# A change to a kernel

A Trainium2 kernel in raw Bass for eight cores. Each change is traced through the code before it is run; then its result is given, and at the end why.

## The inputs

From the reference program:

~~~python
D_MODEL = 1024
BATCH = 16
SEQ = 256
DEPTH = 1
DEC_BATCH = 2
DEC_SEQ = 1024
PAST_LEN = 512
GRID_W = 64
GLA_HEADS = 4
GLA_DK = 64
GLA_DV = 128
GLA_QK = GLA_HEADS * GLA_DK
GLA_WIDTH = GLA_HEADS * GLA_DV
GLA_GATE_RANK = 16
GLA_GATE_TEMP = 16.0
GLA_CHUNK = 64
DIFF_HEADS = 4
DIFF_DH = 64
DIFF_DV = 2 * DIFF_DH
DIFF_QK = DIFF_HEADS * 2 * DIFF_DH
DIFF_WIDTH = DIFF_HEADS * DIFF_DV
MIX_WIDTH = GLA_WIDTH + DIFF_WIDTH
ROPE_PAIRS = DIFF_DH // 4
ROPE_BASE = 10000.0
Q_BLOCK = 128
EPS = 1e-6
PROJ_SIZES = (GLA_QK, GLA_QK, GLA_WIDTH, GLA_GATE_RANK, GLA_GATE_RANK, DIFF_QK, DIFF_QK, DIFF_WIDTH, MIX_WIDTH)
PROJ_WIDTH = 3616
def setup_inputs(seed: int = 0) -> dict:
    key = jax.random.key(seed)
    ks = jax.random.split(key, 19)
    def nrm(k, shape, s):
        return s * jax.random.normal(k, shape, jnp.float32)
    return {
        'x_prompt': nrm(ks[0], (BATCH, SEQ, D_MODEL), 1.0),
        'x_sample': nrm(ks[1], (DEC_BATCH, DEC_SEQ, D_MODEL), 1.0),
        'cache_diff_k': nrm(ks[2], (DEC_BATCH, DEPTH, PAST_LEN, DIFF_HEADS, 2, DIFF_DH), 1.0),
        'cache_diff_v': nrm(ks[3], (DEC_BATCH, DEPTH, PAST_LEN, DIFF_HEADS, DIFF_DV), 1.0),
        'state_gla_fwd': nrm(ks[4], (DEC_BATCH, DEPTH, GLA_HEADS, GLA_DK, GLA_DV), 1.0),
        'state_gla_bwd': nrm(ks[5], (DEC_BATCH, DEPTH, GLA_HEADS, GLA_DK, GLA_DV), 1.0),
        'c': nrm(ks[6], (DEC_BATCH, D_MODEL), 1.0),
        'c_ctx': nrm(ks[7], (D_MODEL,), 1.0),
        'norm_gain': 1.0 + nrm(ks[8], (DEPTH, D_MODEL), 0.02),
        'w_mod': nrm(ks[9], (DEPTH, D_MODEL, 3 * D_MODEL), D_MODEL ** -0.5),
        'b_mod': nrm(ks[10], (DEPTH, 3 * D_MODEL), 0.02),
        'w_in': nrm(ks[11], (DEPTH, D_MODEL, PROJ_WIDTH), D_MODEL ** -0.5),
        'w_gla_alpha': nrm(ks[12], (DEPTH, 2, GLA_GATE_RANK, GLA_QK), GLA_GATE_RANK ** -0.5),
        'b_gla_alpha': 1.0 + nrm(ks[13], (DEPTH, 2, GLA_QK), 0.5),
        'diff_lambda': nrm(ks[14], (DEPTH, 4, DIFF_DH), 0.1),
        'gla_head_gain': 1.0 + nrm(ks[15], (DEPTH, GLA_DV), 0.02),
        'diff_head_gain': 1.0 + nrm(ks[16], (DEPTH, DIFF_DV), 0.02),
        'w_out': nrm(ks[17], (DEPTH, MIX_WIDTH, D_MODEL), MIX_WIDTH ** -0.5),
        'final_gain': 1.0 + nrm(ks[18], (D_MODEL,), 0.02),
    }
~~~

## The kernel

This version passes the check below. Parts that the changes do not touch are left out, as marked.

~~~python
import math
from contextlib import ExitStack
import numpy as np
import concourse.bass as bass
import concourse.mybir as mybir
from concourse.bass_utils import run_bass_kernel_spmd
F32 = mybir.dt.float32
BF16 = mybir.dt.bfloat16
AF = mybir.ActivationFunctionType
ALU = mybir.AluOpType
AX = mybir.AxisListType
N_CORES = 8
D = 1024
EPS = 1e-6
NTOK = 1536
NTILE = 12
PROJ = 3616
LAM_INIT = 0.2
SCALE_GLA = 0.125
SCALE_ATT = 0.125
C_LF01, C_LB01, C_LF16, C_LB16, C_MSF16, C_MSB16, C_ID, C_R, C_ONES, C_ONES16 = [i * 128 for i in range(10)]
C_TM = 10 * 128
NCONST = 10 * 128 + 4
M_DIR, M_DIR16, M_LR, M_SAME = 0, 6, 12, 16
NMASK = 16 + 3 * 128
SAME = {(0, 1): 0, (0, 2): 1, (1, 2): 2}
ARENA_BYTES = 207 * 1024
class Region:
    def __init__(self, arena, base, end):
        self.arena, self.base, self.cur, self.end = arena, base, base, end
# ... lines 31 to 43 left out
class Eng:
    def __init__(self, e, own):
        self.e, self.own, self.n, self.passed = e, own, 0, {}
    def wait_ge(self, sem, value):
        if value > self.passed.get(sem.name, 0):
            self.e.wait_ge(sem, value)
            self.passed[sem.name] = value
    def step(self, ins):
        ins.then_inc(self.own, 1)
        self.n += 1
        return self.n
def spread(main, side, lead=0):
    o, done = [], 0
    for n, it in enumerate(main):
        o += it
        if n >= lead:
            want = len(side) * (n - lead + 1) // (len(main) - lead)
            for s in side[done:want]:
                o += s
            done = want
    return o
def attention_steps():
    jobs = [(ci, h, p) for ci in range(3) for h in range(4) for p in range(1 if ci < 2 else 6)]
    steps = [[("qk",) + jobs[0], ("qk",) + jobs[1]]]
    for n, job in enumerate(jobs):
        st = [("qk",) + jobs[n + 2]] if n + 2 < len(jobs) else []
        st.append(("av",) + job)
        if job[2] == (0 if job[0] < 2 else 5):
            st.append(("ap",) + job[:2])
        steps.append(st)
    return steps
def work_order():
    o = []
    o += [("sq", 0), ("st", 0), ("rs", 0), ("xn", 0)] + [("md", nb) for nb in range(3)]
    o += [("sq", 1), ("st", 1), ("rs", 1), ("xn", 1), ("md", 3), ("mt",), ("h", 0), ("h", 1)]
    main = [("gq", 0, 0), ("gq", 1, 0)] + [("ab", T) for T in range(4)] + [("gq", 0, 1), ("gq", 1, 1)]
    main += [("ab", T) for T in range(4, 8)] + [("gv", T) for T in range(8)]
    main += [("ab", T) for T in range(8, 12)] + [("gv", T) for T in range(8, 12)]
    late = {("gv", 1): [("sq", 2)], ("gv", 3): [("st", 2), ("rs", 2), ("xn", 2)], ("gv", 5): [("h", 2)]}
    for T in range(12):
        after = main[main.index(("ab", T)) + 2]
        if T < 6:
            late.setdefault(after, []).insert(0, ("tr", T))
        if T % 2:
            late.setdefault(after, []).insert(0, ("lr", T // 2))
    for it in main:
        o += [it] + late.get(it, [])
    main, pend = [], []
    for h in range(4):
        main.append([("dq", h), ("rx", "q", h, 1)] + pend)
        pend = [("rr", "q", h, 1)]
    for h in range(4):
        main.append([("dk", h), ] + pend + [("rx", "k", h, 0), ("rx", "k", h, 1)])
        pend = []
        main.append([("dp", h), ("rr", "k", h, 0), ("rr", "k", h, 1)])
    side = [[("gz", u)] for u in (6, 7, 8, 0, 1)] + [[("gw", 8)], [("gz", 2)], [("gw", 7)], [("gz", 3)], [("gw", 6)], [("od",)],
            [("gz", 4)], [("gw", 0)], [("gz", 5)], [("gw", 1)], [("gw", 2)], [("gw", 3)], [("gw", 4)], [("gw", 5)]]
    o += spread(main, side)
    main = [[("G", 0, T)] for T in range(6)] + [[("dv", T)] for T in (8, 0, 9, 1, 10, 2, 11, 3, 4, 5, 6, 7)]
    main += [[("G", 1, T)] for T in range(6)]
    def post(T, half):
        return [[("hs", T, half)], [("hs", T + 1, half)], [("hp", T, half)], [("hp", T + 1, half)], [("ot", T, half)], [("ot", T + 1, half)]]
    steps = attention_steps()
    side = [[it] for it in (("gc", 0), ("gd", 0), ("gc", 1), ("oA",), ("ga", 0), ("gA", 0), ("gc", 2), ("ga", 1), ("gc", 3), ("gd", 1), ("go", 0),
                            ("ga", 2), ("gA", 1), ("hs", 0, 0), ("gc", 4), ("hs", 1, 0), ("ga", 3), ("hp", 0, 0), ("gc", 5), ("gd", 2), ("hp", 1, 0),
                            ("go", 1), ("gA", 2), ("ot", 0, 0), ("ga", 4), ("hs", 2, 0))]
    side += [steps[0], [("ot", 1, 0)], [("hs", 3, 0)], [("ga", 5)], [("hp", 2, 0)], steps[1], [("hp", 3, 0)], [("go", 2)], steps[2],
             [("ot", 2, 0)], [("hs", 4, 0)], steps[3], [("ot", 3, 0)], [("hs", 5, 0)], steps[4], [("hp", 4, 0)], steps[5], [("hp", 5, 0)], steps[6],
             [("ot", 4, 0)], steps[7], [("ot", 5, 0)], steps[8]]
    o += spread(main, side, 1)
    o += [("mr", 4), ("mr", 5)] + [("gb", i, nb) for i in range(2) for nb in range(2)]
    ends = post(0, 1) + [[("op", 0)], [("op", 1)], [("fs", 0)], [("fs", 1)], [("fn", 0)], [("fn", 1)]]
    ends += post(2, 1) + [[("op", 2)], [("op", 3)], [("fs", 2)], [("fs", 3)], [("fn", 2)], [("fn", 3)]]
    rest = steps[9:]
    for h in range(3):
        n = 6 * h + 6
        rest[n] = rest[n] + [("hs", "s", h)]
        rest[n + 1] = rest[n + 1] + [("hp", "s", h)]
        rest[n + 3] = rest[n + 3] + [("ot", "s", h)]
    o += spread(rest, ends)
    o += [("op", 4), ("op", 5), ("hs", "s", 3), ("hp", "s", 3), ("ot", "s", 3)]
    o += [("oq", 4), ("oq", 5), ("fs", 4), ("fs", 5), ("fn", 4), ("fn", 5)]
    return o
def evacuator(it):
    k = it[0]
    if k in ("rs", "gz", "gw", "gc", "gd", "od", "gb", "ot", "qk", "dv"):
        return "A"
    if k in ("ab", "gv", "gq", "tr", "dp"):
        return "A" if it[1] % 2 else "D"
    return "D"
NBANKS = {"st": 1, "mr": 1, "md": 1, "gq": 1, "ab": 1, "tr": 1, "lr": 1, "gv": 1, "dq": 2, "rr": 1, "gb": 1, "dk": 2, "dp": 1,
          "dv": 1, "G": 1, "gz": 1, "gw": 1, "gc": 1, "gd": 1, "od": 1, "gA": 2, "oA": 2, "ga": 2, "go": 2, "ot": 1, "qk": 2, "av": 2, "op": 2}
def build_program():
    nc = bass.Bass("TRN2", target_bir_lowering=False)
    def din(name, shape):
        return nc.dram_tensor(name, list(shape), F32, kind="ExternalInput").ap()
    def dout(name, shape):
        return nc.dram_tensor(name, list(shape), F32, kind="ExternalOutput").ap()
    xT_d = din("xT", [8, 128, NTOK])
    xtm_d = din("xtm", [768, D])
    cvT_d = din("cvT", [128, 8, 2])
    gainT_d = din("gainT", [128, 8])
# ... lines 146 to 169 left out
    with es:
        sems = {}
        def sem(name):
            if name not in sems:
                sems[name] = es.enter_context(nc.semaphore(name))
            return sems[name]
        P, A, V, G_, S_ = [Eng(e, sem("own_" + n)) for n, e in
                           (("pe", nc.tensor), ("act", nc.scalar), ("dve", nc.vector), ("pool", nc.gpsimd), ("sp", nc.sync))]
        ORDER = work_order()
        WHERE = {it: n for n, it in enumerate(ORDER)}
        NTH = {}
        BANKS, BEFORE, EV = {}, {}, {}
        count = {}
        held = {}
        def last_read(it):
            k = it[0]
            if k == "st":
                return WHERE[("rs", it[1])]
            if k in ("dq", "dk"):
                return WHERE[("rx", k[1], it[1], 1)]
            if k == "go":
                return WHERE[("hp", 2 * it[1] + 1, 0)]
            if k == "av":
                return WHERE[("ap",) + it[1:3]]
            if k == "md":
                return WHERE[("mt",)]
            if k == "op" and it[1] >= 4:
                return WHERE[("oq", it[1])]
            return WHERE[it]
        def free_banks(it):
            sets = [(b,) for b in range(8)] if NBANKS[it[0]] == 1 else [(b, b + 1) for b in (0, 2, 4, 6)]
            age = {c: max(last_read(held[b]) if b in held else -1 for b in c) for c in sets}
            c = min(sets, key=lambda c_: age[c_])
            if age[c] >= WHERE[it]:
                raise RuntimeError("no bank for %s" % (it,))
            return list(c)
        for it in ORDER:
            k = it[0]
            count[k] = count.get(k, 0) + 1
# ... lines 209 to 212 left out
            if k in NBANKS:
                if k == "av" and it[3] > 0:
                    BANKS[it], BEFORE[it] = BANKS[it[:3] + (0,)], []
                elif k == "md" and it[1] > 0:
                    BANKS[it], BEFORE[it] = BANKS[("md", 0)], []
                else:
# ... lines 219 to 222 left out
        for it in ORDER:
            k = it[0]
            if k == "st":
                EV[it] = EV[("rs", it[1])]
            if k == "av":
                EV[it] = EV[("ap",) + it[1:3]]
            if k in ("dq", "dk"):
                EV[it] = EV[("rx", k[1], it[1], 1)]
            if k == "go":
                EV[it] = EV[("hp", 2 * it[1] + 1, 0)]
            if k == "md":
                EV[it] = EV[("mt",)]
            if k == "op" and it[1] >= 4:
                EV[it] = EV[("oq", it[1])]
        MM = {it: (sem("mm_" + it[0]), NTH[it]) for it in ORDER if it[0] in NBANKS}
        psum = nc.alloc_psum_tensor("psb", [128, 8, 512], F32)
        banks = [psum[:, i, :] for i in range(8)]
        def psb(it, i=0):
            return banks[BANKS[it][i]]
        def psb2(it):
            return psum[:, BANKS[it][0]:BANKS[it][0] + 2, :]
        arena = nc.alloc_sbuf_tensor("arena", [128, ARENA_BYTES], mybir.dt.uint8)
# ... lines 245 to 271 left out
        def zone(n):
            r = Region(arena, z0.cur, z0.cur + n)
            z0.cur += n
            if z0.cur > ARENA_BYTES:
                raise RuntimeError("arena too small by %d" % (z0.cur - ARENA_BYTES))
            return r
        def again(z, skip=0):
            return Region(arena, z.base + skip, z.end)
# ... lines 280 to 295 left out
        woutb = t.take([128, 8, D], BF16)
# ... lines 297 to 312 left out
        E = [t.take([128, 2, 512], BF16) for _ in range(4)]
        t = again(z5, 9 * 1024)
        od2 = t.take([128, 2, 4, 128], F32)
        xt = [t.take([128, D], F32) for _ in range(2)]
# ... lines 317 to 330 left out
        oT1 = t.take([128, 6, 4, 128], BF16)
# ... lines 332 to 343 left out
        EB = [t.take([128, 2, 256], F32) for _ in range(2)]
# ... lines 345 to 368 left out
        H_ACT = [(0, 3, 6), (0, 1, 2, 3, 4, 5), (0, 1, 2, 3, 4, 5)]
        H_DONE = [(3, 5), (9, 7), (15, 9)]
        def h_chunk(e, blk, kc):
            if kc in H_ACT[blk]:
                e.wait_ge(sem("hA"), (H_DONE[blk - 1][0] if blk else 0) + H_ACT[blk].index(kc) + 1)
            else:
                e.wait_ge(sem("hD"), (H_DONE[blk - 1][1] if blk else 0) + [c_ for c_ in range(8) if c_ not in H_ACT[blk]].index(kc) + 1)
        def h_done(e, blk):
            e.wait_ge(sem("hA"), H_DONE[blk][0])
            e.wait_ge(sem("hD"), H_DONE[blk][1])
        OWN = [(0, 512), (512, 256)]
        SAMPLE = [(512, 512), (1024, 512)]
        PROMPTS = [(0, 512)]
        xT_v = xT_d.rearrange("k p t -> p k t")
        WJOBS = [("win", 512), ("win", 1056), ("win", 1568), ("win", 2592), ("win", 2080), ("win", 3104), ("mod", 4), ("mod", 5)]
        WAT = {j: i for i, j in enumerate(WJOBS)}
        def wslot(job):
            i = WAT[job]
            return wbuf[i % 3], sem("d_w%d" % (i % 3)), 16 * (i // 3 + 1)
        def last(kind, *start):
            return [it for it in ORDER if it[:1 + len(start)] == (kind,) + start][-1]
        WLAST = [last("gv"), last("dq"), last("dp"), last("G", 0), last("dv"), last("G", 1), last("mr"), last("mr")]
        WLAST[2] = max(last("dp"), last("dk"), key=lambda it: WHERE[it])
        JOBS = [it for it in ORDER if it[0] == "qk"]
        RX = [it for it in ORDER if it[0] == "rx"]
        POSTS = [it[1:] for it in ORDER if it[0] == "hs"]
        OPS = [it for it in ORDER if it[0] == "op" and it[1] < 4 or it[0] == "oq"]
        ONO = {it[1]: i + 1 for i, it in enumerate(OPS)}
        PNO = {p: i for i, p in enumerate(POSTS)}
        STORES = [it for it in ORDER if it[0] in ("dp", "dv") and it[1] < 4]
        SNO = {it: i for i, it in enumerate(STORES)}
        FIRST, FIRST_MID, SECOND, SECOND_MID = range(4)
        def gla_buffers_free(e):
            e.wait_ge(sem("ropeadd"), 12)
            e.wait_ge(*MM[last("rr")])
        def first_weights_done(e):
            e.wait_ge(*MM[last("ab")])
            e.wait_ge(*MM[last("tr")])
            e.wait_ge(*MM[last("lr")])
        def sums_done(e):
            for k_ in ("gw", "gc", "gd", "od", "oA", "gA"):
                e.wait_ge(*MM[last(k_)])
        def kblock(ci, h, kb):
            if ci < 2:
                T = 2 * ci + kb
            elif kb < 4:
                return ckT[h][:, kb * 128:(kb + 1) * 128], cv1[kb][:, h, 0:129]
            else:
                T = kb
            return dkT[:, h, T * 128:(T + 1) * 128], dv1[T][:, h, 0:129]
        def pe():
            def mm(out, lhsT, rhs, start, stop):
                return nc.tensor.matmul(out, lhsT=lhsT, rhs=rhs, start=start, stop=stop)
            def fm(it, wb, c0, ranges):
                for kc in range(8):
                    for ri, (t0, nt) in enumerate(ranges):
                        h_chunk(P, (t0 + nt - 1) // 512, kc)
                        ins = mm(psb(it, ri)[:, 0:nt], wb[:, kc, c0:c0 + 128], hT[t0 // 512][:, kc, t0 % 512:t0 % 512 + nt],
                                 kc == 0, kc == 7)
                ins.then_inc(MM[it][0], 1)
            def tm(it, wb, c0, n, T):
                for kc in range(8):
                    h_chunk(P, T // 4, kc)
                    ins = mm(psb(it)[:, 0:n], hT[T // 4][:, kc, (T % 4) * 128:(T % 4 + 1) * 128], wb[:, kc, c0:c0 + n],
                             kc == 0, kc == 7)
                ins.then_inc(MM[it][0], 1)
            ident = constb[:, C_ID:C_ID + 128]
            for it in ORDER:
                k = it[0]
                if k in NBANKS:
                    for b in BEFORE[it]:
                        P.wait_ge(*EV[b])
                if k == "st":
                    b = it[1]
                    P.wait_ge(sem("onesb"), 1)
# ... lines 444 to 492 left out
                elif k == "rr":
# ... lines 494 to 497 left out
                    P.wait_ge(sem("rxA"), n)
                    mm(psb(it)[:, 0:nt], constb[:, C_R:C_R + 128], rx[(n - 1) % 4][:, 0:nt], True, True).then_inc(MM[it][0], 1)
                elif k == "gb":
                    _, i, nb = it
                    P.wait_ge(sem("selr"), 1)
                    P.wait_ge(*EV[("mr", 5)])
                    mm(psb(it), selr[:, i, :], mrow_g[0:2, nb * 512:(nb + 1) * 512], True, True).then_inc(MM[it][0], 1)
                elif k == "gz":
                    u = it[1]
# ... lines 507 to 537 left out
                elif k == "gc":
                    T = it[1]
# ... lines 540 to 568 left out
                elif k == "gA":
# ... lines 570 to 573 left out
                    for second in range(2 if p_ < 2 else 1):
                        for d in range(2):
                            T = 2 * p_ + (d ^ second)
# ... lines 577 to 593 left out
                elif k == "ga":
                    T = it[1]
# ... lines 596 to 603 left out
                elif k == "go":
                    p_ = it[1]
                    P.wait_ge(sem("sxb"), p_ + 1)
                    for i in range(2):
                        T = 2 * p_ + i
                        P.wait_ge(*EV[("ga", T)])
                        for j in range(2):
                            for hp in range(2):
                                h = 2 * j + hp
                                ob = psb(it, hp)[:, (i * 2 + j) * 128:(i * 2 + j + 1) * 128]
                                for d in range(2):
                                    mm(ob, attm[T % 3][:, hp * 2 + j, d * 128:(d + 1) * 128], gv_tm[T][:, h * 128:(h + 1) * 128], d == 0, False)
                                ds = [d for d in range(2) if p_ == 2 or d != i]
                                for d in ds:
                                    sb_ = sxb[p_] if d != i else s_inb
                                    ins = mm(ob, qtil[T][hp * 64:(hp + 1) * 64, d, j, :], sb_[hp * 64:(hp + 1) * 64, d * 2 + j, :], False, d == ds[-1])
                    ins.then_inc(MM[it][0], 1)
                elif k == "ot":
                    n = PNO[it[1:]]
                    P.wait_ge(sem("ogb"), n + 1)
                    for h in range(2 if it[1] == "s" else 4):
                        ins = mm(psb(it)[:, h * 128:(h + 1) * 128], ogb[n % 2][:, h * 128:(h + 1) * 128], ident, True, True)
                    ins.then_inc(MM[it][0], 1)
                elif k == "qk":
                    _, ci, h, p = it
                    if ci < 2:
                        P.wait_ge(*EV[("dp", h)])
                        P.wait_ge(sem("dqp"), 4)
                    else:
                        P.wait_ge(sem("ropeadd"), 12)
                        P.wait_ge(sem("d_ck"), 64)
                    for i in range(2):
                        kap, _ = kblock(ci, h, 2 * p + i)
                        for m in range(2):
                            ins = mm(psb(it, m)[:, i * 256:(i + 1) * 256], kap[m * 64:(m + 1) * 64, :],
                                     dqT[h][m * 64:(m + 1) * 64, ci * 256:ci * 256 + 256], True, True)
                    ins.then_inc(MM[it][0], 1)
                elif k == "av":
                    _, ci, h, p = it
                    nkb = 2 if ci < 2 else 12
                    job = ("qk",) + it[1:]
                    P.wait_ge(*EV[job])
                    P.wait_ge(sem("dv1s"), NTILE)
                    if ci == 2:
                        P.wait_ge(sem("d_cv"), 64)
                        P.wait_ge(sem("cvs"), 4)
                    es_ = E[(NTH[job] - 1) % 4]
                    for i in range(2):
                        kb = 2 * p + i
                        _, vap = kblock(ci, h, kb)
                        if ci < 2 or kb >= 4:
                            P.wait_ge(*EV[("dv", 2 * ci + kb if ci < 2 else kb)])
                        for qb in range(2):
                            for m in range(2):
                                ins = nc.tensor.matmul(psb(it, qb)[:, m * 129:(m + 1) * 129], lhsT=es_[:, m, i * 256 + qb * 128:i * 256 + (qb + 1) * 128], rhs=vap,
                                                       start=(kb == 0 and m == 0), stop=(kb == nkb - 1 and m == 1), skip_group_check=True)
                    ins.then_inc(MM[it][0], 1)
                elif k == "op":
                    T = it[1]
                    P.wait_ge(sem("d_wout"), 32)
                    P.wait_ge(*EV[("ot", T, 0)])
                    if T < 4:
                        P.wait_ge(*EV[("ot", T, 1)])
                    for nb in range(2):
                        for mc in range(8 if T < 4 else 7):
                            if T >= 4 and mc >= 4:
                                P.wait_ge(*EV[("ot", "s", mc - 4)])
                            o_ = oT0[T][:, mc, :] if mc < 4 else oT1[:, T, mc - 4, :]
                            ins = mm(psb(it, nb), o_, woutb[:, mc, nb * 512:(nb + 1) * 512], mc == 0, mc == 7)
                        if T < 4:
                            ins.then_inc(sem("op_done"), 1)
                elif k == "oq":
                    T = it[1]
                    P.wait_ge(*EV[("ot", "s", 3)])
                    for nb in range(2):
                        mm(psb(("op", T), nb), oT1[:, T, 3, :], woutb[:, 7, nb * 512:(nb + 1) * 512], False, True).then_inc(sem("op_done"), 1)
        def act():
            a = nc.scalar
            A.wait_ge(sem("d_small"), 48)
            a.activation(out=cs, in_=cvT, func=AF.Silu).then_inc(sem("cs"), 1)
            for it in ORDER:
                k = it[0]
                mine = evacuator(it) == "A"
                if k in NBANKS and mine:
                    A.wait_ge(*MM[it])
                if k == "sq":
                    b = it[1]
                    if b >= 2:
                        A.wait_ge(*MM[("st", b - 2)])
                    for hf in range(2):
                        A.wait_ge(sem("d_x%d%d" % (b, hf)), 16)
                        k1 = 4 + 2 * hf
                        a.activation(out=sqb[b % 2][:, hf * 4:k1, :], in_=xu[b][:, hf * 4:k1, :], func=AF.Square).then_inc(sem("sqA"), 1)
                elif k == "rs":
                    b = it[1]
                    A.wait_ge(*MM[("st", b)])
                    A.wait_ge(sem("epsb"), 1)
                    a.activation(out=rs1[b % 2], in_=psb(("st", b)), func=AF.Ln, bias=epsb, scale=1.0 / D).then_inc(EV[it][0], 1)
                    A.wait_ge(*EV[it])
                    if b >= 2:
# ... lines 704 to 720 left out
                elif k == "ab" and mine:
                    T = it[1]
# ... lines 723 to 730 left out
                elif k == "tr" and mine:
                    T = it[1]
# ... lines 733 to 749 left out
                elif k in ("dp", "dv") and mine:
                    T = it[1]
# ... lines 752 to 792 left out
                elif k == "hs":
# ... lines 794 to 799 left out
                    if T == "s":
                        A.wait_ge(sem("od"), NTH[("ap", 2, half)])
                        ins = a.activation(out=junk2[i][:, 0:256].rearrange("p (t v) -> p t v", t=2), in_=od[2][:, :, half, :], func=AF.Square, scale=128.0 ** -0.5)
                    elif half == 0:
                        A.wait_ge(*MM[("go", T // 2)])
                        jv = junk2[i].rearrange("p (j hp v) -> p hp j v", hp=2, j=2)
                        ov = psb2(("go", T // 2))[:, :, T % 2 * 256:T % 2 * 256 + 256].rearrange("p hp (j v) -> p hp j v", j=2)
# ... lines 807 to 811 left out
                elif k == "ot":
                    _, T, half = it
                    pv = psb(it).rearrange("p (h t) -> p h t", h=4)
                    if T == "s":
                        a.copy(out=oT1[:, 4:6, half, :], in_=pv[:, 0:2, :]).then_inc(EV[it][0], 1)
                    elif half == 0:
                        A.wait_ge(sem("khat"), 9)
                        a.copy(out=oT0[T], in_=pv).then_inc(EV[it][0], 1)
                    else:
                        A.wait_ge(*MM[("go", 2)])
                        a.copy(out=oT1[:, T], in_=pv).then_inc(EV[it][0], 1)
                elif k == "qk":
                    n = NTH[it] - 1
# ... lines 825 to 829 left out
                elif k == "fs":
                    T = it[1]
                    A.wait_ge(sem("yadd"), NTH[it])
                    A.wait_ge(*MM[("go", 2)])
                    if NTH[it] > 1:
                        A.wait_ge(sem("fsq"), NTH[it] - 1)
# ... lines 836 to 838 left out
        def dve():
# ... lines 840 to 842 left out
            for it in ORDER:
# ... lines 844 to 847 left out
                if k == "sq":
                    b = it[1]
                    if b >= 2:
                        V.wait_ge(*MM[("st", b - 2)])
                    V.wait_ge(sem("d_x%d1" % b), 16)
                    v.tensor_tensor(out=sqb[b % 2][:, 6:8, :], in0=xu[b][:, 6:8, :], in1=xu[b][:, 6:8, :], op=ALU.mult).then_inc(sem("sqD"), 1)
# ... lines 854 to 918 left out
                elif k == "ab" and mine:
                    T = it[1]
# ... lines 921 to 928 left out
                elif k == "tr" and mine:
                    T = it[1]
# ... lines 931 to 967 left out
                elif k == "dp" and mine:
                    T = it[1]
# ... lines 970 to 990 left out
                elif k == "gc":
                    T = it[1]
# ... lines 993 to 998 left out
                elif k == "ga":
                    T = it[1]
                    av, pv = attm[T % 3], psb2(it).rearrange("p b (j c) -> p (b j) c", j=2)
                    V.wait_ge(sem("attm0"), 3)
                    if T >= 3:
                        V.wait_ge(*MM[("go", (T - 3) // 2)])
                    for r0, c0 in ((0, 0), (64, 64)):
                        ins = v.tensor_tensor(out=av[r0:r0 + 64, :, c0:c0 + 192], in0=pv[r0:r0 + 64, :, c0:c0 + 192],
# ... lines 1007 to 1027 left out
                    def by(kind):
                        return dd[p_][:, kind, :].unsqueeze(2).to_broadcast([128, 4, 128])
# ... lines 1030 to 1055 left out
                elif k == "hp":
                    _, T, half = it
                    n = PNO[(T, half)]
                    i = n % 2
                    V.wait_ge(sem("rsh"), n + 1)
                    if T == "s":
                        V.wait_ge(sem("od"), NTH[("ap", 2, half)])
                        ins = v.tensor_tensor(out=on1[i][:, 0:2, :], in0=od[2][:, :, half, :], in1=rsh[i][:, 0:2].unsqueeze(2).to_broadcast([128, 2, 128]), op=ALU.mult)
                    elif half == 0:
                        V.wait_ge(sem("hsq"), PNO[(T | 1, 0)] + 1)
                        ov = on1[i].rearrange("p (j hp) v -> p hp j v", hp=2)
                        rv = rsh[i].rearrange("p (j hp) -> p hp j", hp=2)
                        pv = psb2(("go", T // 2))[:, :, T % 2 * 256:T % 2 * 256 + 256].rearrange("p hp (j v) -> p hp j v", j=2)
                        ins = v.tensor_tensor(out=ov, in0=pv, in1=rv.unsqueeze(3).to_broadcast([128, 2, 2, 128]), op=ALU.mult)
                    else:
                        V.wait_ge(sem("od"), NTH[("ap", T // 2, 3)])
                        ins = v.tensor_tensor(out=on1[i], in0=od[T // 2][:, T % 2], in1=rsh[i].unsqueeze(2).to_broadcast([128, 4, 128]), op=ALU.mult)
                    ins.then_inc(EV[it][0], 1)
                    V.wait_ge(*EV[it])
                    if n >= 2:
                        V.wait_ge(*MM[("ot",) + POSTS[n - 2]])
                    if T == "s":
                        V.wait_ge(sem("G"), 12)
                        v.tensor_tensor(out=ogb[i][:, 0:256].rearrange("p (t v) -> p t v", t=2), in0=on1[i][:, 0:2, :],
                                        in1=Gt[:, 4:6, 512 + half * 128:640 + half * 128], op=ALU.mult).then_inc(sem("ogb"), 1)
                    else:
                        V.wait_ge(sem("G"), NTH[("G", half, T)])
                        v.tensor_tensor(out=ogb[i], in0=on1[i].rearrange("p h v -> p (h v)"), in1=Gt[:, T, half * 512:(half + 1) * 512],
                                        op=ALU.mult).then_inc(sem("ogb"), 1)
                elif k == "ap":
                    _, ci, h = it
                    n = NTH[it] - 1
                    job = ("av", ci, h, 0 if ci < 2 else 5)
                    V.wait_ge(*MM[job])
                    V.wait_ge(sem("kt"), 6)
                    if ci == 2:
                        V.wait_ge(*MM[("go", 2)])
                    V.wait_ge(sem("nlam"), 1)
                    ov = psb2(job)[:, :, 0:258].rearrange("p q (m c) -> p q m c", m=2)
                    r4 = rr[n % 2].rearrange("p (q m) -> p q m", q=2)
                    c = V.step(v.reciprocal(out=r4.unsqueeze(3), in_=ov[:, :, :, 128:129]))
                    V.wait_ge(V.own, c)
                    v.tensor_tensor(out=t1, in0=ov[:, :, :, 0:128], in1=r4.unsqueeze(3).to_broadcast([128, 2, 2, 128]),
                                    op=ALU.mult).then_inc(EV[it][0], 1)
                    V.wait_ge(*EV[it])
                    v.scalar_tensor_tensor(out=od[ci][:, :, h, :], in0=t1[:, :, 1], scalar=nlam, in1=t1[:, :, 0], op0=ALU.mult,
                                           op1=ALU.add).then_inc(sem("od"), 1)
                elif k == "oq" or k == "op" and it[1] < 4:
                    T = it[1]
                    n = ONO[T]
                    ii = 0 if T < 4 else 1
                    V.wait_ge(*MM[last("G")])
                    if n > 2:
                        V.wait_ge(sem("d_y%d" % (T % 2)), 16 * ((n - 1) // 2))
                    V.wait_ge(*EV[("gb", 1, 1)])
                    for nb in range(2):
                        V.wait_ge(sem("op_done"), 2 * (n - 1) + nb + 1)
                        ins = v.tensor_tensor(out=xn[T % 2][:, nb * 512:(nb + 1) * 512], in0=psb(("op", T), nb), in1=gt_bc[ii][:, nb * 512:(nb + 1) * 512],
                                              op=ALU.mult)
                    ins.then_inc(EV[it][0], 1)
                    V.wait_ge(*EV[it])
                    V.wait_ge(sem("d_xt%d" % (T % 2)), 16 * ((n + 1) // 2))
                    v.tensor_tensor(out=xn[T % 2], in0=xn[T % 2], in1=xt[T % 2], op=ALU.add).then_inc(sem("yadd"), 1)
                elif k == "fn":
                    T = it[1]
# ... lines 1121 to 1123 left out
        def pool():
            p = nc.gpsimd
            def load_weights(i):
                job = WJOBS[i]
                buf, s, _ = wslot(job)
                if i >= 3:
                    G_.wait_ge(*MM[WLAST[i - 3]])
                c0 = job[1] if job[0] == "win" else job[1] * 512
                src = win_d if job[0] == "win" else wmod_d
                p.dma_start(out=buf, in_=src[:, c0:c0 + 512].rearrange("(k p) n -> p k n", p=128)).then_inc(s, 16)
# ... lines 1134 to 1148 left out
            for it in ORDER:
# ... lines 1150 to 1164 left out
                elif k == "gc":
                    T = it[1]
                    n = NTH[it]
                    G_.wait_ge(*EV[it])
                    if n > 2:
                        G_.wait_ge(*MM[("ga", T - 2)])
                    G_.wait_ge(*EV[("tr", 4)])
                    G_.wait_ge(*EV[("tr", 5)])
# ... lines 1173 to 1179 left out
                    p.tensor_tensor(out=g_, in0=g_, in1=hg[:, nb:nb + 1, :].to_broadcast([128, 4, 128]), op=ALU.mult).then_inc(sem("G"), 1)
                elif k == "hs":
# ... lines 1182 to 1185 left out
                    if n >= 2:
                        G_.wait_ge(EV[("hp",) + POSTS[n - 2]][0], EV[("hp",) + POSTS[n - 2]][1])
                    c = G_.step(p.tensor_scalar(out=ssq[i], in0=ssq[i], scalar1=EPS, scalar2=None, op0=ALU.add))
                    G_.wait_ge(G_.own, c)
                    p.tensor_tensor(out=rsh[i], in0=ssq[i], in1=mhalf, op=ALU.pow).then_inc(sem("rsh"), 1)
                elif k == "fs":
                    T = it[1]
# ... lines 1193 to 1201 left out
                if it == ("dv", 11):
                    G_.wait_ge(*MM[it])
                    for h in range(4):
                        p.dma_start(out=ckT[h], in_=ckT_d[h]).then_inc(sem("d_ck"), 16)
                    for t_ in range(4):
                        p.memset(cv1[t_][:, :, 128:130], 1.0).then_inc(sem("cvs"), 1)
# ... lines 1208 to 1213 left out
        def sp():
            q = nc.sync
            def load_x(b):
                for hf in range(2):
                    q.dma_start(out=xu[b][:, hf * 4:(hf + 1) * 4, :], in_=xT_v[:, hf * 4:(hf + 1) * 4, b * 512:(b + 1) * 512]).then_inc(sem("d_x%d%d" % (b, hf)), 16)
# ... lines 1219 to 1222 left out
            q.dma_start(out=mask, in_=mask_d[:, 0:16]).then_inc(sem("d_mask"), 16)
            S_.wait_ge(sem("d_wm1"), 16)
            load_x(1)
            h_done(S_, 0)
            S_.wait_ge(*wslot(WJOBS[0])[1:])
            load_x(2)
            q.dma_start(out=hg, in_=hgain_d.rearrange("(a v) -> a v", a=2).partition_broadcast(128)).then_inc(sem("d_hg"), 16)
            q.dma_start(out=dlam, in_=dlam_d.partition_broadcast(128)).then_inc(sem("d_dlam"), 16)
            h_done(S_, 1)
            q.dma_start(out=rcos, in_=cos_d).then_inc(sem("d_rope"), 16)
            q.dma_start(out=rsin, in_=sin_d).then_inc(sem("d_rope"), 16)
            for it in ORDER:
                k = it[0]
                if it in SNO:
                    T = it[1]
                    n = SNO[it]
                    S_.wait_ge(*EV[it])
                    dst = ndk_d if k == "dp" else ndv_d
                    q.dma_start(out=dst[T * 128:(T + 1) * 128, :], in_=ostage[n % 2]).then_inc(sem("d_os%d" % (n % 2)), 16)
                elif it == last("gw"):
                    S_.wait_ge(*MM[("od",)])
                    for u in range(6, 9):
                        S_.wait_ge(*MM[("gw", u)])
                    q.dma_start(out=s0, in_=s0_d.rearrange("p (c v) -> p c v", c=4)).then_inc(sem("d_s0"), 16)
                elif k == "gA" and it[1] < 2:
                    S_.wait_ge(*EV[it])
                    q.dma_start(out=ns_d[it[1]], in_=sx[it[1]].rearrange("p c v -> p (c v)")).then_inc(sem("d_ns"), 16)
                elif k == "mr" and it[1] == 4:
                    sums_done(S_)
                    S_.wait_ge(*EV[("oA",)])
                    q.dma_start(out=bmod_g, in_=bmod_d.partition_broadcast(2)).then_inc(sem("d_bmod"), 16)
                    S_.wait_ge(*MM[("go", 2)])
                    S_.wait_ge(sem("d_ns"), 32)
                    q.dma_start(out=fgain, in_=fgain_d.partition_broadcast(128)).then_inc(sem("d_fg"), 16)
                    for T in range(2):
                        q.dma_start(out=xt[T], in_=xtm_d[T * 128:(T + 1) * 128, :]).then_inc(sem("d_xt%d" % T), 16)
                elif k == "op" and it[1] < 4:
                    T = it[1]
                    S_.wait_ge(sem("yadd"), ONO[T])
                    q.dma_start(out=xt[T % 2], in_=xtm_d[(T + 2) * 128:(T + 3) * 128, :]).then_inc(sem("d_xt%d" % (T % 2)), 16)
                elif k == "fn":
                    T = it[1]
                    S_.wait_ge(sem("yn"), NTH[it])
                    dst = yp_d[T * 128:(T + 1) * 128, :] if T < 4 else ys_d[(T - 4) * 128:(T - 3) * 128, :]
                    q.dma_start(out=dst, in_=xn[T % 2]).then_inc(sem("d_y%d" % (T % 2)), 16)
            for T in range(2):
                S_.wait_ge(sem("d_y%d" % T), 48)
            S_.wait_ge(sem("d_ns"), 32)
            for n in range(2):
                S_.wait_ge(sem("d_os%d" % n), 64)
        pe()
        act()
# ... lines 1275 to 1278 left out
def _consts():
# ... lines 1280 to 1290 left out
    R = np.zeros((128, 128), np.float32)
# ... lines 1292 to 1317 left out
def make_in_maps(x_prompt, x_sample, cache_diff_k, cache_diff_v, state_gla_fwd, state_gla_bwd, c, c_ctx,
# ... lines 1319 to 1336 left out
    for j in range(N_CORES):
# ... lines 1338 to 1341 left out
        X = np.concatenate([x_prompt[2 * j], x_prompt[2 * j + 1], x_sample[b][tok]], axis=0)
# ... lines 1343 to 1382 left out
_NC_CACHE = {}
def kernel(**inputs):
    maps = make_in_maps(**inputs)
    if "nc" not in _NC_CACHE:
        _NC_CACHE["nc"] = build_program()
    nc = _NC_CACHE["nc"]
    res = run_bass_kernel_spmd(nc, maps, core_ids=list(range(N_CORES)))
    return assemble(res.results)
~~~

## The check

Each version is built for the chip and then run in the instruction-level simulator with its race detector on. The run must end, and the outputs must be finite and agree with the reference within bounds. A version can fail by a data race, a semaphore race, a deadlock, NaN or inf, wrong values, a read of memory that it has not written, or a refusal by the build. The simulator fills memory that was never written with NaN and refuses most reads of bytes that still belong to an earlier tile.

## Change 1, to the kernel above

~~~diff
--- before.py
+++ after.py
@@ -63,7 +63,7 @@
             done = want
     return o
 def attention_steps():
-    jobs = [(ci, h, p) for ci in range(3) for h in range(4) for p in range(1 if ci < 2 else 6)]
+    jobs = [(ci, h, p) for ci in (2, 0, 1) for h in range(4) for p in range(1 if ci < 2 else 6)]
     steps = [[("qk",) + jobs[0], ("qk",) + jobs[1]]]
     for n, job in enumerate(jobs):
         st = [("qk",) + jobs[n + 2]] if n + 2 < len(jobs) else []
@@ -100,29 +100,29 @@
             [("gz", 4)], [("gw", 0)], [("gz", 5)], [("gw", 1)], [("gw", 2)], [("gw", 3)], [("gw", 4)], [("gw", 5)]]
     o += spread(main, side)
     main = [[("G", 0, T)] for T in range(6)] + [[("dv", T)] for T in (8, 0, 9, 1, 10, 2, 11, 3, 4, 5, 6, 7)]
-    main += [[("G", 1, T)] for T in range(6)]
-    def post(T, half):
-        return [[("hs", T, half)], [("hs", T + 1, half)], [("hp", T, half)], [("hp", T + 1, half)], [("ot", T, half)], [("ot", T + 1, half)]]
-    steps = attention_steps()
     side = [[it] for it in (("gc", 0), ("gd", 0), ("gc", 1), ("oA",), ("ga", 0), ("gA", 0), ("gc", 2), ("ga", 1), ("gc", 3), ("gd", 1), ("go", 0),
                             ("ga", 2), ("gA", 1), ("hs", 0, 0), ("gc", 4), ("hs", 1, 0), ("ga", 3), ("hp", 0, 0), ("gc", 5), ("gd", 2), ("hp", 1, 0),
-                            ("go", 1), ("gA", 2), ("ot", 0, 0), ("ga", 4), ("hs", 2, 0))]
-    side += [steps[0], [("ot", 1, 0)], [("hs", 3, 0)], [("ga", 5)], [("hp", 2, 0)], steps[1], [("hp", 3, 0)], [("go", 2)], steps[2],
-             [("ot", 2, 0)], [("hs", 4, 0)], steps[3], [("ot", 3, 0)], [("hs", 5, 0)], steps[4], [("hp", 4, 0)], steps[5], [("hp", 5, 0)], steps[6],
-             [("ot", 4, 0)], steps[7], [("ot", 5, 0)], steps[8]]
+                            ("go", 1), ("gA", 2), ("ot", 0, 0), ("ga", 4), ("hs", 2, 0), ("ot", 1, 0), ("hs", 3, 0), ("ga", 5), ("hp", 2, 0),
+                            ("hp", 3, 0), ("go", 2), ("ot", 2, 0), ("hs", 4, 0), ("ot", 3, 0), ("hs", 5, 0), ("hp", 4, 0), ("hp", 5, 0),
+                            ("ot", 4, 0), ("ot", 5, 0))]
     o += spread(main, side, 1)
-    o += [("mr", 4), ("mr", 5)] + [("gb", i, nb) for i in range(2) for nb in range(2)]
-    ends = post(0, 1) + [[("op", 0)], [("op", 1)], [("fs", 0)], [("fs", 1)], [("fn", 0)], [("fn", 1)]]
-    ends += post(2, 1) + [[("op", 2)], [("op", 3)], [("fs", 2)], [("fs", 3)], [("fn", 2)], [("fn", 3)]]
-    rest = steps[9:]
-    for h in range(3):
+    steps = attention_steps()
+    for n, it in enumerate([("G", 1, T) for T in range(6)] + [("mr", 4), ("mr", 5)] + [("gb", i, nb) for i in range(2) for nb in range(2)]):
+        steps[1 + 2 * n if n < 6 else 6 + n].append(it)
+    for h in range(4):
         n = 6 * h + 6
-        rest[n] = rest[n] + [("hs", "s", h)]
-        rest[n + 1] = rest[n + 1] + [("hp", "s", h)]
-        rest[n + 3] = rest[n + 3] + [("ot", "s", h)]
-    o += spread(rest, ends)
-    o += [("op", 4), ("op", 5), ("hs", "s", 3), ("hp", "s", 3), ("ot", "s", 3)]
-    o += [("oq", 4), ("oq", 5), ("fs", 4), ("fs", 5), ("fn", 4), ("fn", 5)]
+        steps[n].append(("hs", "s", h))
+        steps[n + 1].append(("hp", "s", h))
+        steps[n + 3].append(("ot", "s", h))
+    steps[28] += [("op", 4)]
+    steps[29] += [("hs", 0, 1)]
+    steps[30] += [("op", 5), ("hs", 1, 1), ("fs", 4)]
+    steps[31] += [("hp", 0, 1), ("fs", 5)]
+    steps[32] += [("hp", 1, 1), ("ot", 0, 1), ("fn", 4)]
+    for st in steps:
+        o += st
+    o += [("hs", 2, 1), ("hs", 3, 1), ("ot", 1, 1), ("fn", 5), ("op", 0), ("hp", 2, 1), ("fs", 0), ("hp", 3, 1), ("op", 1), ("ot", 2, 1), ("ot", 3, 1),
+          ("fn", 0), ("fs", 1), ("op", 2), ("fn", 1), ("fs", 2), ("op", 3), ("fn", 2), ("fs", 3), ("fn", 3)]
     return o
 def evacuator(it):
     k = it[0]
@@ -193,8 +193,6 @@
                 return WHERE[("ap",) + it[1:3]]
             if k == "md":
                 return WHERE[("mt",)]
-            if k == "op" and it[1] >= 4:
-                return WHERE[("oq", it[1])]
             return WHERE[it]
         def free_banks(it):
             sets = [(b,) for b in range(8)] if NBANKS[it[0]] == 1 else [(b, b + 1) for b in (0, 2, 4, 6)]
@@ -232,8 +230,6 @@
                 EV[it] = EV[("hp", 2 * it[1] + 1, 0)]
             if k == "md":
                 EV[it] = EV[("mt",)]
-            if k == "op" and it[1] >= 4:
-                EV[it] = EV[("oq", it[1])]
         MM = {it: (sem("mm_" + it[0]), NTH[it]) for it in ORDER if it[0] in NBANKS}
         psum = nc.alloc_psum_tensor("psb", [128, 8, 512], F32)
         banks = [psum[:, i, :] for i in range(8)]
@@ -392,7 +388,7 @@
         JOBS = [it for it in ORDER if it[0] == "qk"]
         RX = [it for it in ORDER if it[0] == "rx"]
         POSTS = [it[1:] for it in ORDER if it[0] == "hs"]
-        OPS = [it for it in ORDER if it[0] == "op" and it[1] < 4 or it[0] == "oq"]
+        OPS = [it for it in ORDER if it[0] == "op"]
         ONO = {it[1]: i + 1 for i, it in enumerate(OPS)}
         PNO = {p: i for i, p in enumerate(POSTS)}
         STORES = [it for it in ORDER if it[0] in ("dp", "dv") and it[1] < 4]
@@ -408,6 +404,8 @@
         def sums_done(e):
             for k_ in ("gw", "gc", "gd", "od", "oA", "gA"):
                 e.wait_ge(*MM[last(k_)])
+        def block_of(ci, p, i):
+            return 2 * p + i if ci < 2 else (2 * p + 4 + i) % 12
         def kblock(ci, h, kb):
             if ci < 2:
                 T = 2 * ci + kb
@@ -631,32 +629,33 @@
                         P.wait_ge(sem("dqp"), 4)
                     else:
                         P.wait_ge(sem("ropeadd"), 12)
-                        P.wait_ge(sem("d_ck"), 64)
+                        if p >= 4:
+                            P.wait_ge(sem("d_ck"), 64)
                     for i in range(2):
-                        kap, _ = kblock(ci, h, 2 * p + i)
+                        kap, _ = kblock(ci, h, block_of(ci, p, i))
                         for m in range(2):
                             ins = mm(psb(it, m)[:, i * 256:(i + 1) * 256], kap[m * 64:(m + 1) * 64, :],
                                      dqT[h][m * 64:(m + 1) * 64, ci * 256:ci * 256 + 256], True, True)
                     ins.then_inc(MM[it][0], 1)
                 elif k == "av":
                     _, ci, h, p = it
-                    nkb = 2 if ci < 2 else 12
+                    n_p = 1 if ci < 2 else 6
                     job = ("qk",) + it[1:]
                     P.wait_ge(*EV[job])
                     P.wait_ge(sem("dv1s"), NTILE)
-                    if ci == 2:
+                    if ci == 2 and p >= 4:
                         P.wait_ge(sem("d_cv"), 64)
                         P.wait_ge(sem("cvs"), 4)
                     es_ = E[(NTH[job] - 1) % 4]
                     for i in range(2):
-                        kb = 2 * p + i
+                        kb = block_of(ci, p, i)
                         _, vap = kblock(ci, h, kb)
                         if ci < 2 or kb >= 4:
                             P.wait_ge(*EV[("dv", 2 * ci + kb if ci < 2 else kb)])
                         for qb in range(2):
                             for m in range(2):
                                 ins = nc.tensor.matmul(psb(it, qb)[:, m * 129:(m + 1) * 129], lhsT=es_[:, m, i * 256 + qb * 128:i * 256 + (qb + 1) * 128], rhs=vap,
-                                                       start=(kb == 0 and m == 0), stop=(kb == nkb - 1 and m == 1), skip_group_check=True)
+                                                       start=(p == 0 and i == 0 and m == 0), stop=(p == n_p - 1 and i == 1 and m == 1), skip_group_check=True)
                     ins.then_inc(MM[it][0], 1)
                 elif k == "op":
                     T = it[1]
@@ -664,19 +663,13 @@
                     P.wait_ge(*EV[("ot", T, 0)])
                     if T < 4:
                         P.wait_ge(*EV[("ot", T, 1)])
+                    else:
+                        P.wait_ge(*EV[("ot", "s", 3)])
                     for nb in range(2):
-                        for mc in range(8 if T < 4 else 7):
-                            if T >= 4 and mc >= 4:
-                                P.wait_ge(*EV[("ot", "s", mc - 4)])
+                        for mc in range(8):
                             o_ = oT0[T][:, mc, :] if mc < 4 else oT1[:, T, mc - 4, :]
                             ins = mm(psb(it, nb), o_, woutb[:, mc, nb * 512:(nb + 1) * 512], mc == 0, mc == 7)
-                        if T < 4:
-                            ins.then_inc(sem("op_done"), 1)
-                elif k == "oq":
-                    T = it[1]
-                    P.wait_ge(*EV[("ot", "s", 3)])
-                    for nb in range(2):
-                        mm(psb(("op", T), nb), oT1[:, T, 3, :], woutb[:, 7, nb * 512:(nb + 1) * 512], False, True).then_inc(sem("op_done"), 1)
+                        ins.then_inc(sem("op_done"), 1)
         def act():
             a = nc.scalar
             A.wait_ge(sem("d_small"), 48)
@@ -1100,7 +1093,7 @@
                     V.wait_ge(*EV[it])
                     v.scalar_tensor_tensor(out=od[ci][:, :, h, :], in0=t1[:, :, 1], scalar=nlam, in1=t1[:, :, 0], op0=ALU.mult,
                                            op1=ALU.add).then_inc(sem("od"), 1)
-                elif k == "oq" or k == "op" and it[1] < 4:
+                elif k == "op":
                     T = it[1]
                     n = ONO[T]
                     ii = 0 if T < 4 else 1
@@ -1254,12 +1247,13 @@
                     S_.wait_ge(*MM[("go", 2)])
                     S_.wait_ge(sem("d_ns"), 32)
                     q.dma_start(out=fgain, in_=fgain_d.partition_broadcast(128)).then_inc(sem("d_fg"), 16)
-                    for T in range(2):
-                        q.dma_start(out=xt[T], in_=xtm_d[T * 128:(T + 1) * 128, :]).then_inc(sem("d_xt%d" % T), 16)
-                elif k == "op" and it[1] < 4:
-                    T = it[1]
-                    S_.wait_ge(sem("yadd"), ONO[T])
-                    q.dma_start(out=xt[T % 2], in_=xtm_d[(T + 2) * 128:(T + 3) * 128, :]).then_inc(sem("d_xt%d" % (T % 2)), 16)
+                    for _, T in OPS[0:2]:
+                        q.dma_start(out=xt[T % 2], in_=xtm_d[T * 128:(T + 1) * 128, :]).then_inc(sem("d_xt%d" % (T % 2)), 16)
+                elif k == "op" and ONO[it[1]] <= 4:
+                    n = ONO[it[1]]
+                    T = OPS[n + 1][1]
+                    S_.wait_ge(sem("yadd"), n)
+                    q.dma_start(out=xt[T % 2], in_=xtm_d[T * 128:(T + 1) * 128, :]).then_inc(sem("d_xt%d" % (T % 2)), 16)
                 elif k == "fn":
                     T = it[1]
                     S_.wait_ge(sem("yn"), NTH[it])
~~~

### Trace

**Step 1. The diff, hunk by hunk.**
- `attention_steps`: job order becomes ci = 2, 0, 1. Touches NTH of qk and ap, and the E slots.
- `work_order`: G(1,T), mr and gb leave their block and are appended to attention steps. The half-0 posts end before attention. hs/hp/ot "s", op, fs and fn are placed by hand.
- `last_read` and `EV`: the `oq` special cases go. Touches op banks.
- `OPS`: now the six op items.
- `block_of`: new key order for ci 2. The `d_ck`, `d_cv` and `cvs` waits apply only for p >= 4.
- av start/stop flags are rewritten.
- op on PE: one loop over 8 chunks, with `op_done` for every T. DVE takes `k == "op"`.
- SP: xt loads follow the order in OPS.

**Step 2. Job and step numbering.** Jobs 0..23 are (2,h,p), 24..27 are (0,h,0) and 28..31 are (1,h,0). `steps[0]` holds qk of jobs 0 and 1. `steps[k]` holds qk of job k+1 while that exists, then av of job k-1. That gives 33 steps. ap(2,h) follows job 6h+5, so it lands in `steps[6h+6]`: 6, 12, 18, 24. ap(0,3) is in 28 and ap(1,3) in 32.

**Step 3. Does every cached block get its wait?** `(2 * p + 4 + i) % 12` gives 4,5 at p=0, 10,11 at p=3, 0,1 at p=4 and 2,3 at p=5. Blocks below 4, the only ones using ckT and cv1, occur exactly at p >= 4, where `P.wait_ge(sem("d_ck"), 64)` and the `d_cv`/`cvs` waits remain. The reordered sum covers all twelve blocks once.

**Step 4. Do the av flags still begin one accumulation per bank?** Start is true for p=0, i=0, m=0 in each qb bank. By the Trainium skill's PSUM page, that first matmul clears the whole bank's bits, so m=1 overwrites its disjoint columns and later blocks add. For ci<2, n_p=1 puts the stop at i=1, m=1. The flags hold.

**Step 5. Do the xt loads pair with their ops?** OPS is 4, 5, 0, 1, 2, 3. The first loads take T=4 into xt[0] and T=5 into xt[1], rows 512 to 767 of 768. At n=1 SP waits `yadd` 1 and loads T=0 into xt[0]; at n=4 it loads T=3 into xt[1]. DVE waits `16 * ((n + 1) // 2)`: 16, 16, 32, 32, 48, 48, and each parity has three loads. For output stores, n=3 needs d_y0 at 16 from fn 4, n=5 needs 32 from fn 0, and both fn items precede those ops in ORDER.

**Step 6. Do the half-0 posts still run in a feasible order?** The side list has 45 items and main has 18, with lead 1; at n=17 all 45 are emitted. hp(0,0) is side index 17, emitted at n=7, after G(0,0..5) at n=0..5. hp(2,0) and hp(3,0) need ot 0 and ot 1, which precede them. hp(4,0) and hp(5,0) need ot 2 and ot 3, also earlier. go 2 comes after hp(3,0), which is the last reader of go 1. No cycle appears there.

**Step 7. Where do the G items land, and who evacuates them?** The loop `steps[1 + 2 * n if n < 6 else 6 + n].append(it)` places G(1,0) in 1, G(1,1) in 3, G(1,2) in 5, G(1,3) in 7, G(1,4) in 9 and G(1,5) in 11. mr 4 and mr 5 go to 12 and 13, gb to 14..17. `evacuator` lists rs, gz, gw, gc, gd, od, gb, ot, qk and dv for ACT, and the parity kinds do not include G. G therefore falls to `return "D"`: DVE is its evacuator. The DVE G lines are left out, but DVE walks ORDER like the other engines.

**Step 8. What does the first sample post require?** For h=0, n=6: hs("s",0) goes to `steps[6]`, hp("s",0) to `steps[7]`, and ot("s",0) to `steps[9]`. In `steps[7]` the order is qk job 8, av job 6, G(1,3), hp("s",0). DVE on hp with T == "s" executes `V.wait_ge(sem("G"), 12)` before the product with `Gt[:, 4:6, 512 + half * 128:640 + half * 128]`.

How high can `sem("G")` be at that point? Pool increments it once per G item: `p.tensor_tensor(out=g_, ...).then_inc(sem("G"), 1)`. Existing waits such as `NTH[("G", half, T)]` agree with one count per item. Six G(0,T) and G(1,0..3) precede hp("s",0), so the count reaches at most 10 from work DVE has already evacuated.

The missing two are G(1,4) and G(1,5), in steps 9 and 11. Their DVE evacuation is behind hp("s",0) in DVE's own instruction stream. Pool's in-place multiply of Gt for those tiles needs the evacuated value first; the Pool wait line is left out. DVE thus waits for Pool's counts 11 and 12, and Pool waits for DVE work that sits after the waiting instruction.

**Step 9. Can anything break that cycle?** The old text had all of `[("G", 1, T)] for T in range(6)` in the spread before any sample post, so the count 12 was reachable there. In the new text no other increment of `sem("G")` is printed. GpSimd cannot read PSUM by the Trainium skill's PSUM page, so Pool cannot fetch the projection itself. The data say the same: hp("s",0) reads Gt tiles 4 and 5 of half 1, the very tiles G(1,4) and G(1,5) make. PE may run ahead into G(1,4), but that does not advance DVE. SP, ACT and Pool then stop on DVE counts: Pool's later hs waits for hp counts, and PE's ot("s",0) waits for `ogb`.

**Step 10. The remaining places.** For op 4 in `steps[28]`, ot("s",3) is in 27 and `EV[("ot","s",3)]` is waited. Its bank release is DVE's `EV[it]` after the nb=1 read, now once per op. hp("s",2) at 19 needs ot("s",0) from 9. hp(0,1) at 31 needs ot("s",2) at 21. hp(2,1) needs ot(0,1) at 32. fs order 4,5,0,1,2,3 matches `yadd` order. Bank choice holds only av and go for long, so a free pair always exists. Aliases of od2 inside z5 before attention are partly left out; ap for ci 2 keeps its wait on `MM[("go", 2)]`.

**Step 11. Weighing.** The key reordering, xt rotation and final tail are consistent. The hp("s",0) wait for G 12, placed two G items too early on the engine that evacuates them, closes a cycle on every schedule. It precedes any output, so the forecast is a hang. The residual doubt is the unprinted G evacuation.

Verdict before the run: it deadlocks (chance of passing: 5 in 100).

### Result

The version deadlocked.

~~~text
DeadlockException: Deadlock detected!
simulate(): machine quiescent with 5 timeline(s) still parked — deadlock:
  Core 0: DVE waits for PL, PL waits for DVE.
  Core 0: DVE is stuck at I-2876 (EventSemaphore, just before kernel.py:1072): G (Sem244) is 10 and must be >= 12. PL I-3230 (TensorTensor, kernel.py:1173) would add 1, but comes 1 instruction after I-3229, where PL is stuck; 1 more instruction would add to it.
  Core 0: PL is stuck at I-3229 (EventSemaphore, just before kernel.py:1173): ev_GD (Sem130) is 10 and must be >= 11. DVE I-2880 (TensorScalarPtr, kernel.py:974) would add 1, but comes 4 instructions after I-2876, where DVE is stuck; 1 more instruction would add to it.
  Core 0: SP is stuck at I-3354 (EventSemaphore, just before kernel.py:1256): yadd (Sem232) is 0 and must be >= 1. DVE I-2966 (TensorTensor, kernel.py:1111) would add 1, but comes 90 instructions after I-2876, where DVE is stuck; 5 more instructions would add to it.
  Core 0: ACT is stuck at I-2323 (EventSemaphore, just before kernel.py:809): mm_ot (Sem171) is 6 and must be >= 7. PE I-1483 (Matmult, kernel.py:419) would add 1, but comes 2 instructions after I-1481, where PE is stuck; 7 more instructions would add to it.
  Core 0: PE is stuck at I-1481 (EventSemaphore, just before kernel.py:419): ogb (Sem203) is 6 and must be >= 7. DVE I-2877 (TensorTensor, kernel.py:1072) would add 1, but comes 1 instruction after I-2876, where DVE is stuck; 7 more instructions would add to it.
~~~

## Trying a fix

Step 8 found this: DVE waits for `G` 12 with 10 counted, and PL waits for `ev_GD` 11, which DVE adds four instructions after its stop. The repair must put G(1,4) and G(1,5) before hp("s",0). Attention steps 1 to 6 do that without loosening the wait.

~~~diff
--- before.py
+++ after.py
@@ -109,5 +109,5 @@
     steps = attention_steps()
     for n, it in enumerate([("G", 1, T) for T in range(6)] + [("mr", 4), ("mr", 5)] + [("gb", i, nb) for i in range(2) for nb in range(2)]):
-        steps[1 + 2 * n if n < 6 else 6 + n].append(it)
+        steps[1 + n if n < 6 else 6 + n].append(it)
     for h in range(4):
         n = 6 * h + 6
~~~

G(1,5) now lands in steps[6], before hp("s",0) in steps[7], so DVE and Pool can produce all twelve counts of `G` first. Each G still takes one bank, and attention holds at most a few pairs, so bank choice should hold. The main risk is a fault that the hang hid: od2 and oT1 are written earlier than before, over memory whose earlier users are partly left out, and the new tail has never run. Chance of passing: 80 in 100.

The patched version passed the check.

Step 8 found the wait and the bound of 10; `ev_GD` 11 and the four instructions come from the message. The run confirms the cure: with G(1,0) to G(1,5) in steps 1 to 6, all twelve counts of `G` can come before hp("s",0), and the wait is untouched. The feared faults over od2, oT1 and the tail did not show in the check; it was not run on a chip. Given up is the G items' spacing of one every second step. The wait for 12 still covers G(1,0) to G(1,3), which this read does not need.

## Why change 1 failed

The rule comes from the code and the message: a wait cannot need a count that depends on later work in its own in-order stream. In the passing kernel all G(1,T) preceded every sample post, so the fixed total was reachable; change 1 put G(1,4) and G(1,5) behind hp("s",0). A chip would hang too (not run): the Trainium skill's hang page names unsatisfiable waits, and VectorE's queue is strict FIFO.

The trace in hindsight. The forecast was right, and for the real cause: step 8 decided it, with its count of 10 matching the message. Step 6 is false: "The side list has 45 items"; it has 40. Hence "emitted at n=7" is false: at n=7, 40·7//17 = 16, so hp(0,0), index 17, comes at n=8 (40·8//17 = 18). The order it wanted still holds.

Step 9 is false in "SP, ACT and Pool then stop on DVE counts": ACT stops on `mm_ot`, a PE count. Pool does stop on a DVE count, but on `ev_GD`, not at the later hs that the step names. Steps 7 and 8 rested on the left-out DVE evacuation and Pool wait; the message confirms both, closing step 11's doubt.

Step 11 is false in "It precedes any output": the stores to `ndk_d`, `ndv_d` and `ns_d` come earlier in ORDER, and SP, parked at `yadd`, had already passed them. Step 10's "a free pair always exists" came without a count, but `free_banks` raises an error where no banks are free, and both versions were built. The aliases of od2 stay partly left out, and for them there is only the pass of the check.

To carry over. When a work order shared by several engines is rearranged, recount each wait, above all one on a fixed total: how many increments can come from items placed before the waiting item, and whether any missing one needs later work of the waiting engine.
